# A change to a kernel

A Trainium2 kernel in raw Bass. Each change is traced through the code before it is run; then its result is given, and at the end why.

## The inputs

From the reference program:

~~~python
D_MODEL = 1024
BATCH = 1
SEQ = 2048
DEPTH = 1
CHUNK = 64
EPS = 1e-6
GLA_HEADS = 4
GLA_DK = D_MODEL // 2 // GLA_HEADS
GLA_DV = D_MODEL // GLA_HEADS
GLA_RANK = 16
GLA_TAU = 16.0
SWA_HD = 64
SWA_HEADS = D_MODEL // SWA_HD
SWA_KV_HEADS = max(SWA_HEADS // 8, 1)
WINDOW = 128
WINDOW_CHUNKS = max(WINDOW // CHUNK, 1)
ROPE_THETA = 10000.0
GLA_QK = GLA_HEADS * GLA_DK
GLA_V = GLA_HEADS * GLA_DV
SWA_Q = SWA_HEADS * SWA_HD
SWA_KV = SWA_KV_HEADS * SWA_HD
SPLITS = (GLA_QK, GLA_QK, GLA_V, GLA_RANK, GLA_V, SWA_Q, SWA_KV, SWA_KV, SWA_Q, D_MODEL, D_MODEL)
D_IN = GLA_QK + GLA_QK + GLA_V + GLA_RANK + GLA_V + SWA_Q + SWA_KV + SWA_KV + SWA_Q + D_MODEL + D_MODEL
kernel_name = "hybrid_gla_swa_sink_gated_merge"
_drawn_inputs = setup_inputs
def setup_inputs(seed: int = 0) -> dict:
    key = jax.random.key(seed)
    ks = jax.random.split(key, 16)
    f32 = jnp.float32
    x = jax.random.normal(ks[0], (BATCH, SEQ, D_MODEL), f32)
    offset = jax.random.randint(ks[1], (BATCH, 1), 0, 4096, dtype=jnp.int32)
    positions = (offset + jnp.arange(SEQ, dtype=jnp.int32)[None, :]).astype(jnp.int32)
    g_pre = 1.0 + 0.02 * jax.random.normal(ks[2], (DEPTH, D_MODEL), f32)
    w_in = jax.random.normal(ks[3], (DEPTH, D_MODEL, D_IN), f32) * D_MODEL ** -0.5
    w_decay_up = jax.random.normal(ks[4], (DEPTH, GLA_RANK, GLA_QK), f32) * GLA_RANK ** -0.5
    b_decay_up = 0.1 * jax.random.normal(ks[5], (DEPTH, GLA_QK), f32)
    g_gla = 1.0 + 0.02 * jax.random.normal(ks[6], (DEPTH, GLA_HEADS, GLA_DV), f32)
    attn_sinks = 0.5 * jax.random.normal(ks[7], (DEPTH, SWA_HEADS), f32)
    w_branch_gla = jax.random.normal(ks[8], (DEPTH, GLA_V, D_MODEL), f32) * GLA_V ** -0.5
    w_branch_swa = jax.random.normal(ks[9], (DEPTH, SWA_Q, D_MODEL), f32) * SWA_Q ** -0.5
    b_merge = 0.02 * jax.random.normal(ks[10], (DEPTH, 2 * D_MODEL), f32)
    w_out = jax.random.normal(ks[11], (DEPTH, D_MODEL, D_MODEL), f32) * D_MODEL ** -0.5
    g_post = 1.0 + 0.02 * jax.random.normal(ks[12], (DEPTH, D_MODEL), f32)
    return {"x": x, "positions": positions, "g_pre": g_pre, "w_in": w_in,
            "w_decay_up": w_decay_up, "b_decay_up": b_decay_up, "g_gla": g_gla,
            "attn_sinks": attn_sinks, "w_branch_gla": w_branch_gla, "w_branch_swa": w_branch_swa,
            "b_merge": b_merge, "w_out": w_out, "g_post": g_post}
def setup_inputs(seed=0):
    import zlib
    import numpy as np
    out = dict(_drawn_inputs(seed))
    spreads = {}
    factors = {'g_gla': 3.944, 'attn_sinks': 8.0, 'b_merge': 8.0, 'g_post': 4.081}
    for name, (base, spread) in spreads.items():
        noise = np.random.default_rng([zlib.crc32(name.encode()), seed]).standard_normal(out[name].shape)
        drawn = base * np.exp(spread * noise) if base else spread * noise
        out[name] = __import__('jax').numpy.asarray(drawn.astype(out[name].dtype))
    for name, factor in factors.items():
        out[name] = (out[name] * factor).astype(out[name].dtype)
    return out
~~~

## The kernel

This version passes the check below. Parts that the changes do not touch are left out, as marked.

~~~python
import numpy as np
import concourse.bass as bass
from concourse import mybir
from contextlib import ExitStack
P = 128
D = 1024
SEQ = 2048
TB = 512
NB = SEQ // TB
NT = TB // P
KD = D // P
CW = 256
HEADS_A, DK, DV = 4, 128, 256
CH = 64
HD = 64
GH = 8
RANK = 16
TAU = 16.0
EPS = 1e-6
NEG = -1e30
CHUNKS = ([("lr", 0), ("qA", 0), ("vA", 0), ("kA", 0), ("vA", 1), ("qA", 1), ("vA", 2), ("kA", 1),
           ("vA", 3), ("zA", 0), ("zA", 1), ("zA", 2), ("kvB", 0), ("qB", 0), ("qB", 1), ("zA", 3),
# ... lines 23 to 27 left out
NC = len(CHUNKS)
TOKEN_MAJOR = ("kA", "vA", "kvB", "qB", "out")
UNITS = [(2 * c + j, kind, idx, j) for c, (kind, idx) in enumerate(CHUNKS) for j in range(2)
         if not (kind == "lr" and j)]
NU = len(UNITS)
SLOTS = 2 * NC
UNIT_AT = {u: (kind, idx, j) for u, kind, idx, j in UNITS}
FREED_BY_ACT = [u for u, kind, _, _ in UNITS if kind in ("lr", "qA", "mA", "mB", "out")]
FREED_BY_DVE = [u for u, kind, _, _ in UNITS if kind not in ("lr", "qA", "mA", "mB", "out")]
SCRATCH_USERS = [u for u, kind, _, _ in UNITS if kind in ("kA", "zA", "zB", "kvB", "qB")]
NEWTON = 3
NPB = 3
DVE_HALVES = [(2, 0), (2, 1), (13, 1), (NC + 1, 1)]
POOL_HALVES = [(c, half) for c in range(2, NC + 2) for half in range(2) if (c, half) not in DVE_HALVES]
UNIT_LIST = [u for u, _, _, _ in UNITS]
def unit_no(u):
    return UNIT_LIST.index(u) + 1
def dve_no(u):
    return FREED_BY_DVE.index(u) + 1
def act_no(u):
    return FREED_BY_ACT.index(u) + 1
def scratch_no(u):
    return SCRATCH_USERS.index(u) + 1
def of_kind(*kinds):
    return [u for u, kind, _, _ in UNITS if kind in kinds]
Z_UNITS = of_kind("zA", "zB")
V_UNITS, Q_UNITS, K_UNITS = of_kind("vA"), of_kind("qA"), of_kind("kA")
M_UNITS, YB_UNITS = of_kind("mA", "mB"), of_kind("yB")
ROPE_UNITS = of_kind("kvB", "qB")
OUT_UNITS = of_kind("out")
LOGITS = {3: (0, 1), 5: (2, 3)}
LOGIT_BANK = [0, 3, 4, 0]
SUFFIX = {5: (0, 1), 7: (2, 3)}
SUFFIX_BANK = [1, 3, 1, 3]
UPD = {8 + n: n for n in range(16)}
READ = {9 + n: n for n in range(16)}
OTR = {u: e for e, u in enumerate(of_kind("zA"))}
OTR_BANK = [3, 4, 3, 4, 3, 4, 2, 3]
KTR = 28
QTR = {32 + 3 * s: s for s in range(8)}
SCORE = {33 + 3 * s: s for s in range(8)}
PTR = {35 + 3 * s: s for s in range(8)}
PV = {36 + 3 * s: s for s in range(8)}
Y_SPLIT = {u + 1: (e,) for e, u in enumerate(YB_UNITS[:-1])}
Y_SPLIT[YB_UNITS[-1]] = (KD - 2, KD - 1)
XSTAT = {66 + t: t for t in range(NT)}
XRSTD = 70
XNORM = {71 + t: t for t in range(NT)}
XTR = {76 + g: (2 * g, 2 * g + 1) for g in range(4)}
def two_pi_parts(n):
    rest, parts = 2 * np.pi, []
    for _ in range(n - 1):
        unit = 2.0 ** (np.floor(np.log2(abs(rest))) - 6)
        part = float(np.round(rest / unit) * unit)
        parts.append(part)
        rest -= part
    return parts + [float(np.float32(rest))]
CONST_COLS = dict(ident=128, later=128, chunk_of=2, bias_row=1, one=1,
                  half_pi=1, inv_freq=32)
def const_array():
    c = {k: np.zeros((P, n), np.float32) for k, n in CONST_COLS.items()}
    r = np.arange(P)
    c["ident"][r, r] = 1
    c["later"][:] = (r[:, None] > r[None, :]) & (r[:, None] // CH == r[None, :] // CH)
    c["chunk_of"][r, r // CH] = 1
    c["bias_row"][2 * RANK] = 1
    c["one"][:] = 1
    c["half_pi"][:] = np.pi / 2
    c["inv_freq"][:] = (10000.0 ** (-np.arange(HD // 2) / (HD // 2))).astype(np.float32)
    return np.concatenate(list(c.values()), axis=1)
class Count:
    def __init__(self, sem, per_block, unit=1, done_before=0):
        self.sem, self.per, self.unit, self.done_before = sem, per_block, unit, done_before
    def credit(self, eng):
        if self.per > self.done_before:
            eng.sem_inc(self.sem, (self.per - self.done_before) * self.unit)
    def at(self, i, n):
        return i * (self.per * self.unit) + (self.per + n) * self.unit
def build(nc, x, w, w_decay, pos, cols, sinks, gpost, consts, out):
    f32, f32r, i32 = mybir.dt.float32, mybir.dt.float32r, mybir.dt.int32
    ALU, ACT, AX = mybir.AluOpType, mybir.ActivationFunctionType, mybir.AxisListType
    ds = bass.ds
    with ExitStack() as ctx:
        place = {"at": (nc.sbuf_base + 31) // 32 * 32}
        def region(nbytes):
            at = place["at"]
            place["at"] = at + nbytes
            return at
        def tile(name, shape, dt=f32, at=None):
            nbytes = 4 * int(np.prod(shape[1:]))
            return nc.alloc_sbuf_tensor_at(name, list(shape), dt,
                                           offset=region((nbytes + 31) // 32 * 32) if at is None else at)
# ... lines 120 to 124 left out
        at = region(2 * KD * TB * 4)
# ... lines 126 to 128 left out
        K1 = 1024
        at = region(40 * K1)
# ... lines 131 to 141 left out
        at = region(KD * TB * 4)
        oa = tile("oa", [P, NT, D], f32, at)
        y_sum = tile("y_sum", [P, KD, TB], f32, at)
        rows = tile("rows", [P, NT, D], f32, at)
        at = region(16 * K1)
        decay_w = tile("decay_w", [P, NT, HEADS_A * DK], f32, at)
        s_mid = tile("s_mid", [P, DV], f32, at + 12 * K1)
        soft1 = tile("soft1", [P, TB], f32, at + 14 * K1)
        k_rope = tile("k_rope", [P, NT, 2, 2, HD], f32, at)
        prob = [tile(f"prob{s}", [P, GH, P], f32, at + 4 * K1 * s) for s in range(2)]
        prob_t = tile("prob_t", [P, GH, P], f32, at + 8 * K1)
        q_t = [tile(f"q_t{s}", [P, NT, P], f32, at + (12 + 2 * s) * K1) for s in range(2)]
        x_in = tile("x_in", [P, NT, D], f32, at)
        at = region(8 * K1)
        gate = [tile(f"gate{s}", [P, TB], f32, at + 2 * K1 * s) for s in range(4)]
        soft = [tile("soft0", [P, TB], f32, at), soft1]
        log_a = [tile(f"log_a{s}", [P, TB], f32, at + (2 + 2 * s) * K1) for s in range(2)]
        lr_t = tile("lr_t", [P, TB], f32, at + 6 * K1)
        at = region(8 * K1)
        scratch = [[tile(f"scratch{s}{j}", [P, TB], f32, at + (4 * s + 2 * j) * K1) for j in range(2)]
                   for s in range(2)]
        pos_i = tile("pos_i", [P, NB * NT], i32, at + 6 * K1)
        pos_f = tile("pos_f", [P, NB * NT], f32, at + 7 * K1)
        state = tile("state", [P, HEADS_A, DV])
        k_odd = tile("k_odd", [P, 2, NT, P])
        k_even = tile("k_even", [P, 2, NT, P])
        v_odd = tile("v_odd", [P, NT, P])
        v_even = tile("v_even", [P, NT, P])
# ... lines 170 to 174 left out
        cols_sb = tile("cols_sb", [P, 32])
        later_r = tile("later_r", [P, P], f32r)
        half_bm = tile("half_bm", [P, 16])
        quarter_g = tile("quarter_g", [P, 8])
        sink_sb = tile("sink_sb", [P, 16])
        no_chunk = tile("no_chunk", [P, 4, CH])
        decay_s = tile("decay_s", [P, NT, HEADS_A, 2])
        top = [tile(f"top{s}", [P, GH]) for s in range(2)]
        sink_e = [tile(f"sink_e{s}", [P, GH]) for s in range(2)]
        den = [tile(f"den{s}", [P, GH]) for s in range(2)]
        x_stat = tile("row_stat", [P, NT, 2, 6])
        x_sm = tile("row_terms", [P, 10, NT])
        o_stat = [tile(f"out_stat{j}", [P, 2, 2, 6]) for j in range(2)]
# ... lines 188 to 192 left out
        cs, col = {}, 0
# ... lines 194 to 196 left out
        pu = [ctx.enter_context(nc.psum_tensor(f"pu{b}", [P, TB], f32)) for b in range(NPB)]
        pm = [ctx.enter_context(nc.psum_tensor(f"pm{b}", [P, TB], f32)) for b in range(5)]
        def count(name, per, unit=1, done_before=0):
            return Count(ctx.enter_context(nc.semaphore(name)), per, unit, done_before)
        def plain(name):
            return ctx.enter_context(nc.semaphore(name))
        const_in = plain("const_in")
        raw_in = [count(f"raw_in{h}", NC, 16, 2) for h in range(2)]
        x_in_ok = count("x_in_ok", NT, 16)
        x_res_ok = count("x_res_ok", NT, 16)
        stored = count("stored", NT, 16, NT)
        unit_done = count("unit_done", NU)
        logits_ok = count("logits_ok", NT)
        suffix_ok = count("suffix_ok", NT)
        upd_ok = count("upd_ok", 16)
        read_ok = count("read_ok", 16)
        otr_ok = count("otr_ok", KD)
        ktr_ok = count("ktr_ok", 2)
        qtr_ok = count("qtr_ok", 8)
        score_ok = count("score_ok", 8)
        ptr_ok = count("ptr_ok", 8)
        pv_ok = count("pv_ok", 8)
        xtr_ok = count("xtr_ok", KD, done_before=KD)
        w_hi_ok = count("w_hi_ok", 2 * NC, done_before=4)
        freed_act = count("freed_act", len(FREED_BY_ACT))
        act_seq = count("act_seq", NT)
        la_hi_ok = count("la_hi_ok", NT)
        softplus_ok = count("softplus_ok", NT)
        decay_ok = count("decay_ok", NT + 1)
        v_hi_ok = count("v_hi_ok", len(V_UNITS))
        kd_hi_ok = count("kd_hi_ok", len(K_UNITS))
        oa_ok = count("oa_ok", 16)
        z_tanh_ok = count("z_tanh_ok", len(Z_UNITS))
        g_hi_ok = count("g_hi_ok", len(Z_UNITS))
# ... lines 231 to 244 left out
        RSTD_LINKS = 4 + 2 + 3 * NEWTON
        ROW_LINKS = 1 + RSTD_LINKS
# ... lines 247 to 266 left out
        x_rstd_ok = plain("x_rstd_ok")
        w_lo_ok = count("w_lo_ok", len(POOL_HALVES), done_before=3)
        scratch_free = count("scratch_free", len(SCRATCH_USERS))
        y_lo_ok = count("y_lo_ok", KD)
        o_pool_ok = count("o_pool_ok", 2)
        zeroed = plain("zeroed")
        ACT_COUNTS = [la_hi_ok, w_hi_ok, freed_act, act_seq, softplus_ok, decay_ok, v_hi_ok, kd_hi_ok,
                      oa_ok, z_tanh_ok, g_hi_ok, k_odd_ok, q_t_ok, p_exp_ok,
                      pt_even_ok, ob_ok, y_hi_ok, h_hi_ok]
        DVE_COUNTS = [la_lo_ok, w_lo_dve_ok, freed_dve, dve_seq, abs_ok, log_a_ok, state_ok, oa_norm_ok, gated_ok,
                      k_even_ok, v_even_ok, shift_ok, sink_d_ok, p_norm_ok, pt_odd_ok,
                      x_norm_ok, y_sum_ok, o_scaled_ok, o_dve_ok, h_lo_ok]
        PE_COUNTS = [unit_done, logits_ok, suffix_ok, upd_ok, read_ok, otr_ok, ktr_ok, qtr_ok,
                     score_ok, ptr_ok, pv_ok, xtr_ok]
        POOL_COUNTS = [w_lo_ok, scratch_free, y_lo_ok, o_pool_ok, stored]
        SP_COUNTS = raw_in + [x_in_ok, x_res_ok]
        def w_half_no(c, half):
            return 2 * c + half - 3
        def lo_part(c, half):
            made = (c + NC if c < 2 else c, half)
            halves, owner = (DVE_HALVES, w_lo_dve_ok) if made in DVE_HALVES else (POOL_HALVES, w_lo_ok)
            return owner, halves.index(made) + 1 - (len(halves) if c < 2 else 0)
        def as_f32(ap):
            return ap.bitcast(f32)
        block = ctx.enter_context(nc.Block())
        @block.sync
        def _(sp):
            for c in SP_COUNTS:
                c.credit(sp)
            def load_w(c, half):
                sp.dma_start(w_raw[half][:, :, :], w[c, :, half * (KD // 2):(half + 1) * (KD // 2), :]) \
                  .then_inc(raw_in[half].sem, 16)
            def load_x(dst, at, c):
                for t in range(NT):
                    sp.dma_start(dst[:, t, :], x[ds(at + t * P, P), :]).then_inc(c.sem, 16)
# ... lines 302 to 311 left out
            with sp.Fori(0, NB) as i:
                for c in range(2, NC + 2):
# ... lines 314 to 320 left out
                    if c == 39:
                        sp.wait_ge(unit_done.sem, unit_done.at(i, unit_no(75)))
                        load_x(x_res, i * TB, x_res_ok)
            for c in raw_in + [x_in_ok, x_res_ok, stored]:
                sp.wait_ge(c.sem, c.at(NB - 1, c.per))
        @block.tensor
        def _(pe):
# ... lines 328 to 330 left out
            def passes(a_hi, a_lo, b_hi, b_lo):
                return ((a_hi, b_hi), (a_hi, b_lo), (a_lo, b_hi))
            def x_transpose(i, k):
                if k >= 4:
                    pe.wait_ge(h_lo_ok.sem, h_lo_ok.at(i, k - 3))
                for t in range(NT):
                    last = tr(pm[k % 4][:, t * P:(t + 1) * P], x_in[:, t, k * P:(k + 1) * P], cs["ident"])
                last.then_inc(xtr_ok.sem, 1)
            def unit(i, u):
                kind, idx, j = UNIT_AT[u]
# ... lines 341 to 378 left out
                else:
                    for k in range(KD):
                        for n, (b, a) in enumerate(passes(wh, wl, a_hi, a_lo)):
                            last = mm(bank[:, :], b[:, k, j * P:(j + 1) * P], a[:, k, :],
                                      start=(k == 0 and n == 0), stop=(k == KD - 1 and n == 2))
                last.then_inc(unit_done.sem, 1)
            def logits(i, t):
                pe.wait_ge(freed_act.sem, freed_act.at(i, 1))
                if t == 3:
                    pe.wait_ge(log_a_ok.sem, log_a_ok.at(i, 1))
                mm(pm[LOGIT_BANK[t]][:, :], lr_t[0:64, t * P:(t + 1) * P], wdecay_sb[:, :],
                   start=True, stop=True).then_inc(logits_ok.sem, 1)
            def suffix(i, t):
                pe.wait_ge(la_lo_ok.sem, la_lo_ok.at(i, t + 1))
                if t >= 2:
                    pe.wait_ge(decay_ok.sem, decay_ok.at(i, t - 1))
                g = log_a[t % 2]
                for m, a in enumerate((la_hi, la_lo)):
                    mm(pm[SUFFIX_BANK[t]][:, :], later_r[:, :], a[t % 2][:, :], start=(m == 0), stop=(m == 1))
                for h in range(HEADS_A):
                    o = (t * HEADS_A + h) * 2
                    last = mm(pm[2][:, o:o + 2], g[:, h * DK:(h + 1) * DK], cs["chunk_of"],
                              start=True, stop=True)
                last.then_inc(suffix_ok.sem, 1)
            def update(i, n):
                h, t = divmod(n, NT)
                if t % 2 == 0:
                    pe.wait_ge(freed_dve.sem, freed_dve.at(i, dve_no(V_UNITS[2 * h + t // 2])))
                    pe.wait_ge(scratch_free.sem, scratch_free.at(i, scratch_no(K_UNITS[2 * (h // 2) + t // 2])))
                if n == 0:
                    pe.wait_ge(decay_ok.sem, decay_ok.at(i, NT + 1))
                else:
                    pe.wait_ge(state_ok.sem, state_ok.at(i, 2 * n))
                for m, (a, b) in enumerate(passes(kd_hi, kd_lo, v_hi[h % 2], v_lo[h % 2])):
                    for c in range(2):
                        r = slice(c * CH, (c + 1) * CH)
                        last = mm(pm[c][:, 0:DV], a[r, t, (h % 2) * DK:(h % 2 + 1) * DK], b[r, t, :],
                                  start=(m == 0), stop=(m == 2))
                last.then_inc(upd_ok.sem, 1)
            def read_state(i, n):
                h, t = divmod(n, NT)
                pe.wait_ge(state_ok.sem, state_ok.at(i, 2 * n + 2))
                if t == 0:
                    pe.wait_ge(freed_act.sem, freed_act.at(i, act_no(Q_UNITS[h])))
                if n:
                    pe.wait_ge(oa_ok.sem, oa_ok.at(i, n))
                for c, s in enumerate((s_mid[:, :], state[:, h, :])):
                    tok = slice(t * P + c * CH, t * P + (c + 1) * CH)
                    last = mm(pm[2][c * CH:(c + 1) * CH, 0:DV], q_a[h // 2][:, h % 2, tok], s,
                              start=True, stop=True)
                last.then_inc(read_ok.sem, 1)
            def o_transpose(i, e):
                pe.wait_ge(oa_norm_ok.sem, oa_norm_ok.at(i, NT * (e // 2 + 1)))
                if e == 6:
                    pe.wait_ge(oa_ok.sem, oa_ok.at(i, 16))
                elif e >= 2:
                    pe.wait_ge(gated_ok.sem, gated_ok.at(i, e - 1))
                for t in range(NT):
                    last = tr(pm[OTR_BANK[e]][:, t * P:(t + 1) * P], oa[:, t, e * P:(e + 1) * P],
                              cs["ident"])
                last.then_inc(otr_ok.sem, 1)
            def k_transpose(i):
                pe.wait_ge(scratch_free.sem, scratch_free.at(i, scratch_no(25)))
                pe.wait_ge(state_ok.sem, state_ok.at(i, 32))
                for g in range(2):
                    for t in range(NT):
                        last = tr(pm[g][:, t * P:(t + 1) * P],
                                  k_rope[:, t, g, :, :].rearrange("p a b -> p (a b)"), cs["ident"])
                    last.then_inc(ktr_ok.sem, 1)
            def q_transpose(i, s):
                g, t = divmod(s, NT)
                if t == 0:
                    pe.wait_ge(scratch_free.sem, scratch_free.at(i, scratch_no(29 + 6 * g)))
                if s == 0:
                    pe.wait_ge(gated_ok.sem, gated_ok.at(i, 6))
                else:
                    pe.wait_ge(q_t_ok.sem, q_t_ok.at(i, s))
                for e in range(4):
                    last = tr(pm[4][:, e * P:(e + 1) * P],
                              q_rope[:, t, (4 * g + e) * P:(4 * g + e + 1) * P], cs["ident"])
                last.then_inc(qtr_ok.sem, 1)
            def scores_wait(i, s):
                pe.wait_ge(q_t_ok.sem, q_t_ok.at(i, s + 1))
                if s == 0:
                    pe.wait_ge(k_even_ok.sem, k_even_ok.at(i, 3))
                    pe.wait_ge(k_odd_ok.sem, k_odd_ok.at(i, 2))
                    pe.wait_ge(gated_ok.sem, gated_ok.at(i, 7))
                    mm(pm[1][:, 0:2], cs["ident"], cs["chunk_of"], start=True, stop=True)
                else:
                    pe.wait_ge(pt_even_ok.sem, pt_even_ok.at(i, s))
                    pe.wait_ge(pt_odd_ok.sem, pt_odd_ok.at(i, s))
            def scores(i, s):
                g, t = divmod(s, NT)
                q = q_t[s % 2]
                for e in range(4):
                    for par in range(2):
                        dims = slice(par * HD, (par + 1) * HD)
                        for c, keys in enumerate((k_even, k_odd)):
                            rows_ = slice(c * CH, (c + 1) * CH)
                            last = mm(pm[1 + par][rows_, e * P:(e + 1) * P],
                                      q[dims, e, rows_], keys[dims, g, t, :],
                                      start=True, stop=True)
                last.then_inc(score_ok.sem, 1)
            def p_transpose(i, s):
                pe.wait_ge(p_norm_ok.sem, p_norm_ok.at(i, s + 1))
                for hh in range(GH):
                    last = tr(pm[1 + hh // 4][:, (hh % 4) * P:(hh % 4 + 1) * P],
                              prob[s % 2][:, hh, :], cs["ident"])
                last.then_inc(ptr_ok.sem, 1)
            def p_times_v(i, s):
                g, t = divmod(s, NT)
# ... lines 490 to 496 left out
                for c, v in enumerate((v_even, v_odd)):
                    for par in range(2):
                        o = pm[3][par * HD:(par + 1) * HD, :].rearrange("p (e q) -> p e q", e=4)
                        last = mm(o[:, :, c * CH:(c + 1) * CH], v[:, t, g * HD:(g + 1) * HD],
                                  prob_t[:, par * 4:(par + 1) * 4, c * CH:(c + 1) * CH],
                                  start=True, stop=True)
                last.then_inc(pv_ok.sem, 1)
            pe.wait_ge(const_in, 48)
            pe.wait_ge(x_norm_ok.sem, x_norm_ok.at(-1, NT))
# ... lines 506 to 511 left out
            with pe.Fori(0, NB) as i:
                for u in range(SLOTS):
                    if u in LOGITS:
                        for t in LOGITS[u]:
                            logits(i, t)
                    if u in SUFFIX:
                        for t in SUFFIX[u]:
                            suffix(i, t)
                    if u in UPD:
                        update(i, UPD[u])
                    if u in READ:
                        read_state(i, READ[u])
                    if u in OTR:
                        o_transpose(i, OTR[u])
                    if u == KTR:
                        k_transpose(i)
                    if u in PTR:
# ... lines 529 to 546 left out
        def _(act):
            for c in ACT_COUNTS:
                c.credit(act)
            A = nc.scalar.activation
            seq = {"n": 0}
            def link(i, ins):
                seq["n"] += 1
                ins.then_inc(act_seq.sem, 1)
                act.wait_ge(act_seq.sem, act_seq.at(i, seq["n"]))
            def split_w(i, c, half):
                act.wait_ge(raw_in[half].sem, raw_in[half].at(i, c - 1))
                act.wait_ge(unit_done.sem, unit_done.at(i, unit_no(2 * c - 3) if c > 2 else c - 1))
                ks = slice(half * (KD // 2), (half + 1) * (KD // 2))
                A(w_hi[c % 2][:, ks, :], w_raw[half][:, :, :], ACT.Copy).then_inc(w_hi_ok.sem, 1)
            def x_split(i, k):
                act.wait_ge(xtr_ok.sem, xtr_ok.at(i, k + 1))
                A(h_hi[:, k, :], pm[k % 4][:, :], ACT.Copy, scale=cols_sb[:, k:k + 1]) \
                    .then_inc(h_hi_ok.sem, 1)
# ... lines 565 to 574 left out
            act.wait_ge(const_in, 48)
            A(later_r[:, :], cs["later"], ACT.Copy).then_inc(later_ok, 1)
            for k in range(KD):
                x_split(-1, k)
# ... lines 579 to 581 left out
            A(sin[:, :, :].rearrange("p a b -> p (a b)"), ang[:, :], ACT.Sin).then_inc(trig_ok, 1)
            A(cos[:, :, :].rearrange("p a b -> p (a b)"), r_abs[:, :], ACT.Sin, scale=-1.0,
              bias=cs["half_pi"]).then_inc(trig_ok, 1)
            with act.Fori(0, NB) as i:
                seq["n"] = 0
                for u in range(SLOTS):
                    if u >= 2:
                        split_w(i, u // 2 + 1, u % 2)
                    if u in LOGITS:
                        for t in LOGITS[u]:
                            act.wait_ge(abs_ok.sem, abs_ok.at(i, t + 1))
                            link(i, A(soft[t % 2][:, :], soft[t % 2][:, :], ACT.Exp, scale=-1.0))
                        for t in LOGITS[u]:
                            A(soft[t % 2][:, :], soft[t % 2][:, :], ACT.Ln, bias=cs["one"]) \
                                .then_inc(softplus_ok.sem, 1)
                        for t in LOGITS[u]:
                            act.wait_ge(log_a_ok.sem, log_a_ok.at(i, t + 1))
                            if t >= 2:
                                act.wait_ge(suffix_ok.sem, suffix_ok.at(i, t - 1))
                            A(la_hi[t % 2][:, :], log_a[t % 2][:, :], ACT.Copy).then_inc(la_hi_ok.sem, 1)
                    if u in SUFFIX:
                        for t in SUFFIX[u]:
                            act.wait_ge(suffix_ok.sem, suffix_ok.at(i, t + 1))
                            A(decay_w[:, t, :], pm[SUFFIX_BANK[t]][:, :], ACT.Exp, scale=1.0 / TAU) \
                                .then_inc(decay_ok.sem, 1)
                            if t == NT - 1:
                                A(decay_s[:, :, :, :].rearrange("p a b c -> p (a b c)"),
                                  pm[2][:, 0:NT * HEADS_A * 2], ACT.Exp, scale=1.0 / TAU) \
                                    .then_inc(decay_ok.sem, 1)
                    if u in READ:
                        h, t = divmod(READ[u], NT)
                        act.wait_ge(read_ok.sem, read_ok.at(i, READ[u] + 1))
                        if READ[u] == 0:
                            act.wait_ge(stored.sem, stored.at(i, 0))
                        A(oa[:, t, h * DV:(h + 1) * DV], pm[2][:, 0:DV], ACT.Copy).then_inc(oa_ok.sem, 1)
                    if u == KTR:
                        for g in range(2):
                            act.wait_ge(ktr_ok.sem, ktr_ok.at(i, g + 1))
                            if g == 0:
                                act.wait_ge(k_even_ok.sem, k_even_ok.at(i, 1))
# ... lines 622 to 629 left out
                    if u in QTR:
                        s = QTR[u]
                        act.wait_ge(qtr_ok.sem, qtr_ok.at(i, s + 1))
                        if s >= 2:
                            act.wait_ge(score_ok.sem, score_ok.at(i, s - 1))
                        A(q_t[s % 2][:, :, :].rearrange("p a b -> p (a b)"), pm[4][:, :], ACT.Copy) \
                            .then_inc(q_t_ok.sem, 1)
                    if u in PV:
# ... lines 638 to 640 left out
                        A(ob[:, 4 * g:4 * g + 4, t * P:(t + 1) * P],
                          pm[3][:, :].rearrange("p (e q) -> p e q", e=4), ACT.Copy).then_inc(ob_ok.sem, 1)
                    if u in SCORE:
                        s = SCORE[u]
                        act.wait_ge(shift_ok.sem, shift_ok.at(i, s + 1))
                        A(prob[s % 2][:, :, :], prob[s % 2][:, :, :], ACT.Exp).then_inc(p_exp_ok.sem, 1)
                        act.wait_ge(sink_d_ok.sem, sink_d_ok.at(i, s + 1))
                        A(sink_e[s % 2][:, :], sink_e[s % 2][:, :], ACT.Exp).then_inc(p_exp_ok.sem, 1)
                    if u in XTR:
                        for k in XTR[u]:
                            x_split(i, k)
                    if u - 1 in Z_UNITS:
                        _, idx, j = UNIT_AT[u - 1]
                        act.wait_ge(gated_ok.sem, gated_ok.at(i, Z_UNITS.index(u - 1) + 1))
                        A(g_hi[:, 2 * idx + j, :], scratch[SCRATCH_USERS.index(u - 1) % 2][0][:, :],
                          ACT.Copy).then_inc(g_hi_ok.sem, 1)
                    if u == SLOTS - 1:
                        for half in range(2):
                            split_w(i, NC + 1, half)
                    for e in Y_SPLIT.get(u, ()):
                        act.wait_ge(y_sum_ok.sem, y_sum_ok.at(i, e + 1))
                        A(y_hi[:, e, :], y_sum[:, e, :], ACT.Copy).then_inc(y_hi_ok.sem, 1)
                    if u not in UNIT_AT:
                        continue
# ... lines 665 to 668 left out
                    if kind != "kA" and kind not in ("yA", "yB", "kvB", "qB"):
                        act.wait_ge(unit_done.sem, unit_done.at(i, unit_no(u)))
                    if kind == "lr":
                        A(lr_t[0:64, :], bank[0:64, :], ACT.Identity, bias=cs["bias_row"][0:64, :]) \
                            .then_inc(freed_act.sem, 1)
                    elif kind == "vA":
                        A(v_hi[idx % 2][:, 2 * j:2 * j + 2, :].rearrange("p a b -> p (a b)"), bank[:, :],
                          ACT.Copy).then_inc(v_hi_ok.sem, 1)
                    elif kind == "qA":
                        A(q_a[idx][:, j, :], bank[:, :], ACT.Copy, scale=DK ** -0.5) \
                            .then_inc(freed_act.sem, 1)
                    elif kind == "kA":
                        act.wait_ge(freed_dve.sem, freed_dve.at(i, dve_no(u)))
                        if idx:
                            act.wait_ge(upd_ok.sem, upd_ok.at(i, 2 * (j + 1) + NT))
                        A(kd_hi[:, 2 * j:2 * j + 2, :].rearrange("p a b -> p (a b)"), pair[0][:, :],
                          ACT.Copy).then_inc(kd_hi_ok.sem, 1)
                    elif kind in ("zA", "zB"):
                        act.wait_ge(scratch_free.sem, scratch_free.at(i, scratch_no(u) - 2))
                        A(pair[0][:, :], bank[:, :], ACT.Tanh, scale=0.5).then_inc(z_tanh_ok.sem, 1)
                    elif kind in ("mA", "mB"):
                        m = M_UNITS.index(u)
# ... lines 691 to 694 left out
                        A(gate[m % 4][:, :], bank[:, :], ACT.Tanh, scale=0.5,
                          bias=half_bm[:, m:m + 1]).then_inc(freed_act.sem, 1)
                    elif kind == "out":
                        if u == OUT_UNITS[0]:
                            act.wait_ge(y_lo_ok.sem, y_lo_ok.at(i, KD))
                        A(rows[:, 2 * j:2 * j + 2, idx * CW:(idx + 1) * CW],
                          bank[:, :].rearrange("p (a b) -> p a b", a=2), ACT.Copy) \
                            .then_inc(freed_act.sem, 1)
            assert seq["n"] == act_seq.per, seq
        @block.vector
        def _(dve):
            for c in DVE_COUNTS:
                c.credit(dve)
            V = nc.vector
            seq = {"n": 0}
            def link(i, ins):
                seq["n"] += 1
                ins.then_inc(dve_seq.sem, 1)
                dve.wait_ge(dve_seq.sem, dve_seq.at(i, seq["n"]))
            def split_w(i, c, half):
                if (c, half) not in DVE_HALVES:
                    return
                dve.wait_ge(w_hi_ok.sem, w_hi_ok.at(i, w_half_no(c, half)))
                ks = slice(half * (KD // 2), (half + 1) * (KD // 2))
                V.tensor_tensor(w_lo[c % 2][:, ks, :], w_raw[half][:, :, :], as_f32(w_hi[c % 2][:, ks, :]),
                                ALU.subtract).then_inc(w_lo_dve_ok.sem, 1)
            def row_stats(i, stat, src, t, half):
                ins = V.bn_stats(stat[:, t, half, :], src[:, t, half * 512:(half + 1) * 512])
                if t == NT - 1 and half:
                    link(i, ins)
            def row_mean(i, stat, sm, width):
                tiles = stat.shape[1]
                v = stat[:, :, :, :].rearrange("p t h (e c) -> p (t h e) c", c=3)
                flat = sm[:, :, :].rearrange("p a b -> p (a b)")
                n = v.shape[1]
                link(i, V.tensor_tensor(flat[:, 0:n], v[:, :, 1], v[:, :, 1], ALU.mult))
                link(i, V.scalar_tensor_tensor(flat[:, n:2 * n], flat[:, 0:n], float(width * tiles // n),
                                               v[:, :, 2], ALU.mult, ALU.add))
                link(i, V.reduce_sum(sm[:, 8, :], flat[:, n:2 * n].rearrange("p (t e) -> p t e", t=tiles),
                                     AX.X))
                link(i, V.tensor_scalar(sm[:, 9, :], sm[:, 8, :], 1.0 / width, EPS, ALU.mult, ALU.add))
# ... lines 736 to 749 left out
            def add_rows(i, j):
                dve.wait_ge(x_res_ok.sem, x_res_ok.at(i, NT))
                dve.wait_ge(o_scaled_ok.sem, o_scaled_ok.at(i, 2 * j + 2))
                r = rows[:, 2 * j + 1, :]
                V.tensor_tensor(r, r, x_res[:, 2 * j + 1, :], ALU.add).then_inc(o_dve_ok.sem, 1)
            def x_norm(i, t):
                V.tensor_scalar(x_in[:, t, :], x_in[:, t, :], x_sm[:, 5, t:t + 1], None, ALU.mult) \
                    .then_inc(x_norm_ok.sem, 1)
            def x_split(i, k):
                dve.wait_ge(h_hi_ok.sem, h_hi_ok.at(i, k + 1))
                V.scalar_tensor_tensor(h_lo[:, k, :], pm[k % 4][:, :], cols_sb[:, k:k + 1],
                                       as_f32(h_hi[:, k, :]), ALU.mult, ALU.subtract) \
                    .then_inc(h_lo_ok.sem, 1)
# ... lines 763 to 765 left out
            def step(ins):
                prep["n"] += 1
                ins.then_inc(prep_ok, 1)
                dve.wait_ge(prep_ok, prep["n"])
            def whole_turns(scale):
                step(V.tensor_scalar(turns[:, :], ang[:, :], float(1 / (2 * np.pi * scale)), magic,
                                     ALU.mult, ALU.add))
                step(V.tensor_scalar(turns[:, :], turns[:, :], -magic, scale, ALU.add, ALU.mult))
            def take_turns(parts):
                for part in parts:
                    step(V.scalar_tensor_tensor(ang[:, :], turns[:, :], -part, ang[:, :],
                                                ALU.mult, ALU.add))
# ... lines 778 to 826 left out
            with dve.Fori(0, NB) as i:
                seq["n"] = 0
                for u in range(SLOTS):
# ... lines 830 to 834 left out
                    if u in LOGITS:
                        for t in LOGITS[u]:
                            logit = pm[LOGIT_BANK[t]]
                            dve.wait_ge(logits_ok.sem, logits_ok.at(i, t + 1))
                            if t >= 2:
                                dve.wait_ge(log_a_ok.sem, log_a_ok.at(i, t - 1))
# ... lines 841 to 843 left out
                        for t in LOGITS[u]:
                            dve.wait_ge(softplus_ok.sem, softplus_ok.at(i, t + 1))
                            if t >= 2:
                                dve.wait_ge(suffix_ok.sem, suffix_ok.at(i, t - 1))
                            V.scalar_tensor_tensor(log_a[t % 2][:, :], pm[LOGIT_BANK[t]][:, :], 0.0,
                                                   soft[t % 2][:, :], ALU.min, ALU.subtract) \
                                .then_inc(log_a_ok.sem, 1)
                        for t in LOGITS[u]:
                            dve.wait_ge(la_hi_ok.sem, la_hi_ok.at(i, t + 1))
                            V.tensor_tensor(la_lo[t % 2][:, :], log_a[t % 2][:, :],
                                            as_f32(la_hi[t % 2][:, :]), ALU.subtract) \
                                .then_inc(la_lo_ok.sem, 1)
                    if u in UPD:
                        n = UPD[u]
                        h, t = divmod(n, NT)
                        dve.wait_ge(upd_ok.sem, upd_ok.at(i, n + 1))
                        if n == 0:
                            dve.wait_ge(decay_ok.sem, decay_ok.at(i, NT + 1))
                        dve.wait_ge(read_ok.sem, read_ok.at(i, n))
                        V.scalar_tensor_tensor(s_mid[:, :], state[:, h, :], decay_s[:, t, h, 0:1],
                                               pm[0][:, 0:DV], ALU.mult, ALU.add).then_inc(state_ok.sem, 1)
                        dve.wait_ge(state_ok.sem, state_ok.at(i, 2 * n + 1))
                        V.scalar_tensor_tensor(state[:, h, :], s_mid[:, :], decay_s[:, t, h, 1:2],
                                               pm[1][:, 0:DV], ALU.mult, ALU.add).then_inc(state_ok.sem, 1)
                    if u - 1 in READ:
                        h, t = divmod(READ[u - 1], NT)
                        dve.wait_ge(oa_ok.sem, oa_ok.at(i, READ[u - 1] + 1))
                        ins = V.bn_stats(a_stat[:, t, 0, :], oa[:, t, h * DV:(h + 1) * DV])
                        if t == NT - 1:
# ... lines 873 to 879 left out
                    if u == KTR:
                        V.tensor_copy(k_even[:, :, 0, CH:P], k_odd[:, :, NT - 1, CH:P]) \
                            .then_inc(k_even_ok.sem, 1)
                        dve.wait_ge(k_odd_ok.sem, k_odd_ok.at(i, 2))
                        V.tensor_copy(k_even[:, :, :, 0:CH], k_odd[:, :, :, 0:CH]).then_inc(k_even_ok.sem, 1)
                        V.tensor_copy(k_even[:, :, 1:NT, CH:P], k_odd[:, :, 0:NT - 1, CH:P]) \
                            .then_inc(k_even_ok.sem, 1)
# ... lines 887 to 944 left out
                    if u - 1 in Z_UNITS:
# ... lines 946 to 949 left out
                        if kind == "zA":
                            dve.wait_ge(otr_ok.sem, otr_ok.at(i, e + 1))
                            V.scalar_tensor_tensor(pair[0][:, :], pm[OTR_BANK[e]][:, :], quarter_g[:, e:e + 1],
                                                   pair[0][:, :], ALU.mult, ALU.mult) \
# ... lines 954 to 965 left out
                    if kind == "vA":
                        dve.wait_ge(v_hi_ok.sem, v_hi_ok.at(i, V_UNITS.index(u) + 1))
                        hi = v_hi[idx % 2][:, 2 * j:2 * j + 2, :].rearrange("p a b -> p (a b)")
                        V.tensor_tensor(v_lo[idx % 2][:, 2 * j:2 * j + 2, :].rearrange("p a b -> p (a b)"),
                                        bank[:, :], as_f32(hi), ALU.subtract).then_inc(free, 1)
                    elif kind == "kA":
                        dve.wait_ge(unit_done.sem, unit_done.at(i, unit_no(u)))
                        dve.wait_ge(decay_ok.sem, decay_ok.at(i, 2 * j + 2))
                        dve.wait_ge(scratch_free.sem, scratch_free.at(i, scratch_no(u) - 2))
                        V.tensor_tensor(pair[0][:, :].rearrange("p (a b) -> p a b", a=2),
# ... lines 976 to 982 left out
                    elif kind == "yA":
                        e = 2 * idx + j
                        dve.wait_ge(freed_act.sem, freed_act.at(i, act_no(u - 2)))
                        dve.wait_ge(unit_done.sem, unit_done.at(i, unit_no(u)))
                        V.scalar_tensor_tensor(y_sum[:, e, :], gate[e % 4][:, :], 1.0, bank[:, :],
# ... lines 988 to 1031 left out
        def _(pool):
            for c in POOL_COUNTS:
                c.credit(pool)
            G = nc.gpsimd
            TT = G.tensor_tensor
            def split_w(i, c, half):
                if (c, half) in DVE_HALVES:
                    return
                pool.wait_ge(w_hi_ok.sem, w_hi_ok.at(i, w_half_no(c, half)))
                ks = slice(half * (KD // 2), (half + 1) * (KD // 2))
                if c == NC:
                    own = slice(RANK, 2 * RANK)
                    TT(w_hi[0][:, ks, own], w_raw[half][:, :, own], as_f32(w_hi[0][:, ks, own]),
                       ALU.subtract).then_inc(w_lo_ok.sem, 1)
                else:
                    TT(w_lo[c % 2][:, ks, :], w_raw[half][:, :, :], as_f32(w_hi[c % 2][:, ks, :]),
                       ALU.subtract).then_inc(w_lo_ok.sem, 1)
            def add_rows(i, j):
                pool.wait_ge(x_res_ok.sem, x_res_ok.at(i, NT))
                pool.wait_ge(o_scaled_ok.sem, o_scaled_ok.at(i, 2 * j + 1))
                TT(rows[:, 2 * j, :], rows[:, 2 * j, :], x_res[:, 2 * j, :], ALU.add) \
                    .then_inc(o_pool_ok.sem, 1)
            def store_rows(i, j):
                pool.wait_ge(o_pool_ok.sem, o_pool_ok.at(i, j + 1))
                pool.wait_ge(o_dve_ok.sem, o_dve_ok.at(i, j + 1))
                for t in (2 * j, 2 * j + 1):
                    pool.dma_start(out[ds(i * TB + t * P, P), :], rows[:, t, :]).then_inc(stored.sem, 16)
# ... lines 1059 to 1122 left out
ROPE_PREP = 2 + 2 * (2 + 6) + 2
INS = ["x", "w", "w_decay", "pos", "cols", "sinks", "gpost", "consts"]
def kernel(x, positions, g_pre, w_in, w_decay_up, b_decay_up, g_gla, attn_sinks,
# ... lines 1126 to 1140 left out
    w_decay[:2 * RANK] = np.tile(np.asarray(w_decay_up)[0], (2, 1))
# ... lines 1142 to 1152 left out
    args = [nc.dram_tensor(f"in_{n}", arrays[n].shape, mybir.dt.from_np(arrays[n].dtype),
                           kind="ExternalInput").ap() for n in INS]
    out = nc.dram_tensor("out_y", (SEQ, D), mybir.dt.float32, kind="ExternalOutput").ap()
# ... lines 1156 to 1159 left out
~~~

## The check

Each version is built for the chip and then run in the instruction-level simulator with its race detector on. The run must end, and the outputs must be finite and agree with the reference within bounds. A version can fail by a data race, a semaphore race, a deadlock, NaN or inf, wrong values, a read of memory that it has not written, or a refusal by the build. The simulator fills memory that was never written with NaN and refuses most reads of bytes that still belong to an earlier tile.

## Change 1, to the kernel above

~~~diff
--- before.py
+++ after.py
@@ -82,14 +82,15 @@
         parts.append(part)
         rest -= part
     return parts + [float(np.float32(rest))]
-CONST_COLS = dict(ident=128, later=128, chunk_of=2, bias_row=1, one=1,
+CONST_COLS = dict(ident=128, later=128, tau=1, bias_row=1, one=1,
                   half_pi=1, inv_freq=32)
 def const_array():
     c = {k: np.zeros((P, n), np.float32) for k, n in CONST_COLS.items()}
     r = np.arange(P)
     c["ident"][r, r] = 1
-    c["later"][:] = (r[:, None] > r[None, :]) & (r[:, None] // CH == r[None, :] // CH)
-    c["chunk_of"][r, r // CH] = 1
+    last = r % CH == CH - 1
+    c["later"][:] = ((r[:, None] > r[None, :]) | last[None, :]) & (r[:, None] // CH == r[None, :] // CH)
+    c["tau"][:, 0] = np.where(last, 0, 1 / TAU)
     c["bias_row"][2 * RANK] = 1
     c["one"][:] = 1
     c["half_pi"][:] = np.pi / 2
@@ -146,6 +147,7 @@
         at = region(16 * K1)
         decay_w = tile("decay_w", [P, NT, HEADS_A * DK], f32, at)
         s_mid = tile("s_mid", [P, DV], f32, at + 12 * K1)
+        totals = tile("totals", [NT * 2, HEADS_A * DK], f32, at + 8 * K1)
         soft1 = tile("soft1", [P, TB], f32, at + 14 * K1)
         k_rope = tile("k_rope", [P, NT, 2, 2, HD], f32, at)
         prob = [tile(f"prob{s}", [P, GH, P], f32, at + 4 * K1 * s) for s in range(2)]
@@ -160,6 +162,7 @@
         at = region(8 * K1)
         scratch = [[tile(f"scratch{s}{j}", [P, TB], f32, at + (4 * s + 2 * j) * K1) for j in range(2)]
                    for s in range(2)]
+        sums = [scratch[s][1] for s in range(2)]
         pos_i = tile("pos_i", [P, NB * NT], i32, at + 6 * K1)
         pos_f = tile("pos_f", [P, NB * NT], f32, at + 7 * K1)
         state = tile("state", [P, HEADS_A, DV])
@@ -178,7 +181,7 @@
         quarter_g = tile("quarter_g", [P, 8])
         sink_sb = tile("sink_sb", [P, 16])
         no_chunk = tile("no_chunk", [P, 4, CH])
-        decay_s = tile("decay_s", [P, NT, HEADS_A, 2])
+        decay_s = tile("decay_s", [P, HEADS_A, NT, 2])
         top = [tile(f"top{s}", [P, GH]) for s in range(2)]
         sink_e = [tile(f"sink_e{s}", [P, GH]) for s in range(2)]
         den = [tile(f"den{s}", [P, GH]) for s in range(2)]
@@ -204,10 +207,12 @@
         raw_in = [count(f"raw_in{h}", NC, 16, 2) for h in range(2)]
         x_in_ok = count("x_in_ok", NT, 16)
         x_res_ok = count("x_res_ok", NT, 16)
+        totals_in = count("totals_in", NT, 16)
         stored = count("stored", NT, 16, NT)
         unit_done = count("unit_done", NU)
         logits_ok = count("logits_ok", NT)
         suffix_ok = count("suffix_ok", NT)
+        totals_ok = count("totals_ok", 1)
         upd_ok = count("upd_ok", 16)
         read_ok = count("read_ok", 16)
         otr_ok = count("otr_ok", KD)
@@ -221,6 +226,7 @@
         freed_act = count("freed_act", len(FREED_BY_ACT))
         act_seq = count("act_seq", NT)
         la_hi_ok = count("la_hi_ok", NT)
+        sums_ok = count("sums_ok", NT)
         softplus_ok = count("softplus_ok", NT)
         decay_ok = count("decay_ok", NT + 1)
         v_hi_ok = count("v_hi_ok", len(V_UNITS))
@@ -270,13 +276,13 @@
         y_lo_ok = count("y_lo_ok", KD)
         o_pool_ok = count("o_pool_ok", 2)
         zeroed = plain("zeroed")
-        ACT_COUNTS = [la_hi_ok, w_hi_ok, freed_act, act_seq, softplus_ok, decay_ok, v_hi_ok, kd_hi_ok,
+        ACT_COUNTS = [totals_in, la_hi_ok, sums_ok, w_hi_ok, freed_act, act_seq, softplus_ok, decay_ok, v_hi_ok, kd_hi_ok,
                       oa_ok, z_tanh_ok, g_hi_ok, k_odd_ok, q_t_ok, p_exp_ok,
                       pt_even_ok, ob_ok, y_hi_ok, h_hi_ok]
         DVE_COUNTS = [la_lo_ok, w_lo_dve_ok, freed_dve, dve_seq, abs_ok, log_a_ok, state_ok, oa_norm_ok, gated_ok,
                       k_even_ok, v_even_ok, shift_ok, sink_d_ok, p_norm_ok, pt_odd_ok,
                       x_norm_ok, y_sum_ok, o_scaled_ok, o_dve_ok, h_lo_ok]
-        PE_COUNTS = [unit_done, logits_ok, suffix_ok, upd_ok, read_ok, otr_ok, ktr_ok, qtr_ok,
+        PE_COUNTS = [unit_done, logits_ok, suffix_ok, totals_ok, upd_ok, read_ok, otr_ok, ktr_ok, qtr_ok,
                      score_ok, ptr_ok, pv_ok, xtr_ok]
         POOL_COUNTS = [w_lo_ok, scratch_free, y_lo_ok, o_pool_ok, stored]
         SP_COUNTS = raw_in + [x_in_ok, x_res_ok]
@@ -392,21 +398,25 @@
                 pe.wait_ge(la_lo_ok.sem, la_lo_ok.at(i, t + 1))
                 if t >= 2:
                     pe.wait_ge(decay_ok.sem, decay_ok.at(i, t - 1))
-                g = log_a[t % 2]
+                    pe.wait_ge(sums_ok.sem, sums_ok.at(i, t - 1))
                 for m, a in enumerate((la_hi, la_lo)):
-                    mm(pm[SUFFIX_BANK[t]][:, :], later_r[:, :], a[t % 2][:, :], start=(m == 0), stop=(m == 1))
+                    last = mm(pm[SUFFIX_BANK[t]][:, :], later_r[:, :], a[t % 2][:, :],
+                              start=(m == 0), stop=(m == 1))
+                last.then_inc(suffix_ok.sem, 1)
+            def totals_transpose(i):
+                pe.wait_ge(totals_in.sem, totals_in.at(i, NT))
+                mm(pm[2][:, 0:2], cs["ident"], cs["ident"][:, 0:2], start=True, stop=True)
                 for h in range(HEADS_A):
-                    o = (t * HEADS_A + h) * 2
-                    last = mm(pm[2][:, o:o + 2], g[:, h * DK:(h + 1) * DK], cs["chunk_of"],
-                              start=True, stop=True)
-                last.then_inc(suffix_ok.sem, 1)
+                    last = tr(pm[2][:, h * 2 * NT:(h + 1) * 2 * NT], totals[:, h * DK:(h + 1) * DK],
+                              cs["ident"][0:2 * NT, 0:2 * NT])
+                last.then_inc(totals_ok.sem, 1)
             def update(i, n):
                 h, t = divmod(n, NT)
                 if t % 2 == 0:
                     pe.wait_ge(freed_dve.sem, freed_dve.at(i, dve_no(V_UNITS[2 * h + t // 2])))
                     pe.wait_ge(scratch_free.sem, scratch_free.at(i, scratch_no(K_UNITS[2 * (h // 2) + t // 2])))
                 if n == 0:
-                    pe.wait_ge(decay_ok.sem, decay_ok.at(i, NT + 1))
+                    pe.wait_ge(decay_ok.sem, decay_ok.at(i, NT))
                 else:
                     pe.wait_ge(state_ok.sem, state_ok.at(i, 2 * n))
                 for m, (a, b) in enumerate(passes(kd_hi, kd_lo, v_hi[h % 2], v_lo[h % 2])):
@@ -463,7 +473,7 @@
                     pe.wait_ge(k_even_ok.sem, k_even_ok.at(i, 3))
                     pe.wait_ge(k_odd_ok.sem, k_odd_ok.at(i, 2))
                     pe.wait_ge(gated_ok.sem, gated_ok.at(i, 7))
-                    mm(pm[1][:, 0:2], cs["ident"], cs["chunk_of"], start=True, stop=True)
+                    mm(pm[1][:, 0:2], cs["ident"], cs["ident"][:, 0:2], start=True, stop=True)
                 else:
                     pe.wait_ge(pt_even_ok.sem, pt_even_ok.at(i, s))
                     pe.wait_ge(pt_odd_ok.sem, pt_odd_ok.at(i, s))
@@ -519,6 +529,8 @@
                             suffix(i, t)
                     if u in UPD:
                         update(i, UPD[u])
+                        if UPD[u] == 0:
+                            totals_transpose(i)
                     if u in READ:
                         read_state(i, READ[u])
                     if u in OTR:
@@ -585,8 +597,23 @@
             with act.Fori(0, NB) as i:
                 seq["n"] = 0
                 for u in range(SLOTS):
+                    if u in SUFFIX:
+                        for t in SUFFIX[u]:
+                            act.wait_ge(suffix_ok.sem, suffix_ok.at(i, t + 1))
+                            if t == 2:
+                                act.wait_ge(totals_in.sem, totals_in.at(i, 2))
+                            A(sums[t % 2][:, :], pm[SUFFIX_BANK[t]][:, :], ACT.Copy).then_inc(sums_ok.sem, 1)
+                            act.wait_ge(sums_ok.sem, sums_ok.at(i, t + 1))
+                            act.dma_start(totals[2 * t:2 * t + 2, :], sums[t % 2][CH - 1:P:CH, :]) \
+                                .then_inc(totals_in.sem, 16)
+                            A(decay_w[:, t, :], pm[SUFFIX_BANK[t]][:, :], ACT.Exp, scale=cs["tau"]) \
+                                .then_inc(decay_ok.sem, 1)
                     if u >= 2:
                         split_w(i, u // 2 + 1, u % 2)
+                    if u in UPD and UPD[u] == 0:
+                        act.wait_ge(totals_ok.sem, totals_ok.at(i, 1))
+                        A(decay_s[:, :, :, :].rearrange("p a b c -> p (a b c)"),
+                          pm[2][:, 0:NT * HEADS_A * 2], ACT.Exp, scale=1.0 / TAU).then_inc(decay_ok.sem, 1)
                     if u in LOGITS:
                         for t in LOGITS[u]:
                             act.wait_ge(abs_ok.sem, abs_ok.at(i, t + 1))
@@ -599,15 +626,6 @@
                             if t >= 2:
                                 act.wait_ge(suffix_ok.sem, suffix_ok.at(i, t - 1))
                             A(la_hi[t % 2][:, :], log_a[t % 2][:, :], ACT.Copy).then_inc(la_hi_ok.sem, 1)
-                    if u in SUFFIX:
-                        for t in SUFFIX[u]:
-                            act.wait_ge(suffix_ok.sem, suffix_ok.at(i, t + 1))
-                            A(decay_w[:, t, :], pm[SUFFIX_BANK[t]][:, :], ACT.Exp, scale=1.0 / TAU) \
-                                .then_inc(decay_ok.sem, 1)
-                            if t == NT - 1:
-                                A(decay_s[:, :, :, :].rearrange("p a b c -> p (a b c)"),
-                                  pm[2][:, 0:NT * HEADS_A * 2], ACT.Exp, scale=1.0 / TAU) \
-                                    .then_inc(decay_ok.sem, 1)
                     if u in READ:
                         h, t = divmod(READ[u], NT)
                         act.wait_ge(read_ok.sem, read_ok.at(i, READ[u] + 1))
@@ -860,10 +878,10 @@
                         if n == 0:
                             dve.wait_ge(decay_ok.sem, decay_ok.at(i, NT + 1))
                         dve.wait_ge(read_ok.sem, read_ok.at(i, n))
-                        V.scalar_tensor_tensor(s_mid[:, :], state[:, h, :], decay_s[:, t, h, 0:1],
+                        V.scalar_tensor_tensor(s_mid[:, :], state[:, h, :], decay_s[:, h, t, 0:1],
                                                pm[0][:, 0:DV], ALU.mult, ALU.add).then_inc(state_ok.sem, 1)
                         dve.wait_ge(state_ok.sem, state_ok.at(i, 2 * n + 1))
-                        V.scalar_tensor_tensor(state[:, h, :], s_mid[:, :], decay_s[:, t, h, 1:2],
+                        V.scalar_tensor_tensor(state[:, h, :], s_mid[:, :], decay_s[:, h, t, 1:2],
                                                pm[1][:, 0:DV], ALU.mult, ALU.add).then_inc(state_ok.sem, 1)
                     if u - 1 in READ:
                         h, t = divmod(READ[u - 1], NT)
~~~

### Trace

1. Hunks in order.
- `CONST_COLS`/`const_array`: `chunk_of` (2 columns) becomes `tau` (1 column). `later` gains full columns at rows 63 and 127.
- Tiles: `totals` [8, 512] at `at + 8 * K1` of the 16 KiB region; `sums` is another name for `scratch[s][1]`; `decay_s` becomes [P, head, t, 2].
- Semaphores: `totals_in` (4, unit 16), `totals_ok` (1), `sums_ok` (4), each added to a credit list.
- PE: `suffix` loses its four small matmuls into pm[2]; `totals_transpose` is added in slot 8; `update` n=0 waits for `decay_ok` 4, formerly 5; the dummy matmul in `scores_wait` takes `ident[:, 0:2]`.
- ACT: the SUFFIX part moves ahead of `split_w` and gains a copy and a DMA; `decay_s` moves to slot 8.
- DVE: the `decay_s` indices are swapped.

2. Arithmetic of `later`. A matmul gives `lhsT.T @ rhs`, so output row m sums `later[k, m] * a[k]`. For m=10 it is k=11..63, as before. For m=63, the old column was empty; it is now all of k=0..63, and m=127 sums 64..127. Would `decay_w` at rows 63 and 127 become wrong? `scale=cs["tau"]` is 0 there and 1/16 elsewhere, so Exp gives exp(0)=1, the old value. The two passes la_hi and la_lo carry the total, and 1.0 is exact in `later_r`. This closes by arithmetic.

3. Layout of totals. `sums[t % 2][CH-1:P:CH, :]` is 63:128:64, rows 63 and 127, going to `totals[2t:2t+2]`. The transfer is 2 x 512 elements on both sides. The partition step of 64 sits in dim 0, on a DMA; the one-row rule the Trainium skill gives on its SBUF page is for compute engines, and its DMA page warns about non-leading dims only. For head h, `totals[:, h*128:(h+1)*128]` is [8, 128], and its transpose is [128, 8] at columns 8h..8h+7. Column 8h + 2t + c agrees with `decay_s[:, h, t, c]` in [P, 4, 4, 2]. The DVE reads `[:, h, t, 0:1]` and `1:2`. The 8x8 identity matches the 8 input partitions, and all 32 columns are written before ACT reads `0:NT * HEADS_A * 2`.

4. Bytes of `totals`. `decay_w` is 4*512*4 = 8192 bytes, 0..8K. `totals` is 8K..10K. `s_mid` begins at 12K and `soft1` at 14K. Sharers are `prob_t` (8K..12K) and `x_in` (0..16K).
Could the slot-5 DMA overwrite `x_in` while PE still transposes it? ACT's `x_split` waits for `xtr_ok` through k=7 at slot 79 (or in the prologue for block 0), after which ACT starts the block. The DVE normalisation of `x_in` precedes those transposes. Closed.
Could `prob_t` overwrite `totals` early? It holds results of `p_transpose` from slot 35, which PE issues long after the slot-8 read; its `ptr_ok` orders them. The later `x_in` load has its waits in lines left out, but it already has to follow the readers of `prob_t`.

5. Bytes of `sums`. Slots 5 and 7 write `scratch[0][1]` for t=0, 2 and `scratch[1][1]` for t=1, 3. Which other accesses are near? kA units 6 and 7 write `pair[0]`, and ACT reads `pair[0]`; neither printed line names `pair[1]`. The remaining kA lines are partly left out.
Are previous-block users finished? ACT waits for `y_lo_ok.at(i, KD)` before the first out unit, which places Pool's z work behind it, and `y_sum_ok` does the same for the DVE. In block 0, `pos_f` lies at 7K of scratch, inside `scratch[1][1]`; it feeds `ang`, and ACT's Sin instructions on `ang` and `r_abs` come before the loop. The wait before those is left out.
Reuse: at t=2 ACT waits for `totals_in.at(i, 2)`, so both first DMAs have landed before either buffer is rewritten. Next rope users start near slot 24; the DVE has by then waited for `decay_ok` 5, which follows PE's wait for all four DMAs. Closed.

6. `totals_in` numbers. Credit is 64; at(0, 2) = 64+32 = 96; at(0, 4) = 128; at(1, 2) = 160. Two DMAs share a semaphore, and the Trainium skill's DMA page warns that one transfer's partial increments can fill another's count. Can 96 be met while t=0 is incomplete? Only t=0 and t=1 have been issued when ACT waits there, because t=2 follows that wait, so 96 takes all 32 increments. PE's 128 likewise takes all four. Block 1's first DMA follows totals_ok of block 0 through ACT. No foreign increment can meet a wait.
Does the DMA read the copy before it lands? `act.wait_ge(sums_ok.sem, sums_ok.at(i, t + 1))` stands between.

7. Order on ACT, slot 5. Does moving SUFFIX ahead of LOGITS make a cycle? ACT waits for `suffix_ok` 1 and 2. PE in slot 5 runs logits(2), logits(3), then suffix(0), suffix(1). Logits(3) waits for `log_a_ok` 1, and the suffixes wait for `la_lo_ok` 1, 2; all come from DVE slot 3, fed by ACT slot 3. PE reaches slot 5 after unit 4, chunk 2, whose ACT splits ran at slots 2 and 3. Nothing needs ACT's slot-5 LOGITS or split of chunk 3. No cycle.

8. Slot 7. ACT waits for `suffix_ok` 3. PE's suffix(2) waits for `la_lo_ok` 3 (from LOGITS[5]), `decay_ok` 1 and `sums_ok` 1; suffix(3) for 4, 2, 2. ACT slot 5 supplied the `decay_ok` and `sums_ok` counts, and DVE slot 5 the `la_lo_ok` counts. PE needs unit 6 first, chunk 3, split at ACT slots 4 and 5. ACT's own slot-6 kA part needs DVE unit 6, which waits for `decay_ok` 2, supplied at slot 5. The delayed split at ACT slot 7 is chunk 4, needed by unit 8. Closed.

9. Slot 8. ACT runs split_w(c=5), waiting for unit 7, then `totals_ok`. PE runs update(0): `freed_dve` for unit 4, `scratch_free` for unit 6, `decay_ok` 4 from ACT slot 7, all reachable. Then `totals_transpose` waits for 128 and raises `totals_ok`. ACT raises `decay_ok` to 5; the DVE, waiting for `upd_ok` 1 and `decay_ok` 5, continues. PE's update(1) waits for `state_ok` 2 in slot 9, after the transpose. No circle.
Is lowering the wait to 4 safe? Update(0) writes pm[0] and pm[1]. Pm[1] is last read by ACT's copy and Exp of t=2, covered by count 3 of `decay_ok`. Pm[3] is untouched.

10. PSUM pm[2]. Earlier readers are `x_split` k=6 on ACT and DVE. PE's suffix waits on `la_lo_ok`, which the DVE raises after its h_lo work, and ACT's read precedes la_hi. After the transpose ACT reads pm[2]; the next writer is read_state(0), waiting for `state_ok` 2, which the DVE raises only after `decay_ok` 5. No bank overlap.
Within PE, transposes with K=8 use a 32-row tile, while update(0) used rows 0..63 and 64..127. Different row tiles of one tiling mode, unordered, into one bank and quadrant would collide, but those updates go to pm[0] and pm[1], and the dummy in pm[2] spans all 128 rows. Successive transposes share one row tile.
In suffix, bank reuse at t=2, 3 waits for both readers, `sums_ok` and `decay_ok` t-1.

11. Remaining operands. `scale=cs["tau"]` is a [P, 1] per-partition scale, as ACTIVATE takes; Copy of PSUM to SBUF is legal. `cs["chunk_of"]` has no printed use left. `state` updates on the DVE still read `decay_s` after count 5. WAR on `decay_s` in the next block: ACT's write follows a whole block of DVE `state_ok` work that ACT has waited behind through `read_ok`. The log_a buffers still wait for `suffix_ok` t-1.

12. Weighing. No printed line leaves an unordered access, cycle or wrong index. The riskiest new access is the ACT DMA through `scratch[s][1]` into shared `totals`; `totals_in.at(i, 2)` and PE's `totals_in.at(i, NT)` close it. Residual doubt lies in the kA and z lines left out that may touch `pair[1]`, and in the strided partition slice. The forecast is a pass.

Verdict before the run: it passes the check (chance of passing: 83 in 100).

### Result

The version passed the check.

## Why change 1 passed

A near version failed with a semaphore race:

~~~text
SemaphoreRace: Activation (I-4835) waits for semaphore $105 totals_in >= 80, which can be met by Activation (I-4786) (incremented it to 80) and also by Activation (I-4791) (incremented it to 96): on hardware the wait may pass after either.
~~~

From that version to this one:

~~~diff
--- before.py
+++ after.py
@@ -601,6 +601,6 @@
                         for t in SUFFIX[u]:
                             act.wait_ge(suffix_ok.sem, suffix_ok.at(i, t + 1))
-                            if t >= 2:
-                                act.wait_ge(totals_in.sem, totals_in.at(i, t - 1))
+                            if t == 2:
+                                act.wait_ge(totals_in.sem, totals_in.at(i, 2))
                             A(sums[t % 2][:, :], pm[SUFFIX_BANK[t]][:, :], ACT.Copy).then_inc(sums_ok.sem, 1)
                             act.wait_ge(sums_ok.sem, sums_ok.at(i, t + 1))
~~~

The place most easily broken is the reuse of `sums[t % 2]`: at t=2 ACT copies into `sums[0]`, which the t=0 DMA may still be reading. The DMAs for t=0 and t=1 are both in flight on `totals_in`, so only their full sum shows that the first has ended. `act.wait_ge(totals_in.sem, totals_in.at(i, 2))` asks for (4 + 2) * 16 = 96 in the first block: the credit of 64 plus all 32 increments issued by then. The t=2 DMA is issued after that wait, so nothing else can meet it. It also frees `sums[1]`, so t=3 needs no wait.

The near version waited for `totals_in.at(i, t - 1)`, which is 80 at t=2. The message says that I-4786 can meet it, raising the count to 80, and that I-4791 can too, raising it to 96; likely these are the t=0 and t=1 DMAs.

The deciding rule is in the Trainium skill's DMA page and in the message: with two DMAs in flight on one semaphore, a partial count does not say which has landed. The page is harsher than the message's steps of 16. By its rule for k, a two-partition copy issued from ACT uses k=2, so 14 increments come at once from each DMA, and 64 + 28 = 92 passes 80 before any data lands (not run).

PE's `totals_in.at(i, NT)` likewise takes all four.

The trace in hindsight. The forecast was right. Step 6 decided it: it recounted 96, 128 and 160 correctly and closed the shared semaphore by what had been issued before the wait, which is the point where the near version failed. Step 1 is false in "full columns at rows 63 and 127": the diff's `last[None, :]` selects columns 63 and 127, each filled with ones on the 64 rows of its own chunk; step 2 uses it correctly. Step 5 rested on left-out lines for `pair[1]` in the kA and z work and for the wait before the Sin instructions; step 4 left the later `x_in` load to left-out waits. The simulator pass settles those doubts and the strided partition slice for this run only, with nothing shown for the chip.

To carry over. When DMAs that share one semaphore feed reused buffers, check that each wait equals the sum of all increments issued before it, unless the increments it leaves out are ordered after those it counts; without that order a smaller count cannot name the DMA that finished.
